# A change to a kernel

A Trainium2 kernel in raw Bass. Each change is traced through the code before it is run; then its result is given, and at the end why.

## The inputs

From the reference program:

~~~python
D_MODEL = 1024
BATCH = 1
SEQ = 512
DEPTH = 1
DSA_HEADS = 8
DSA_HEAD_DIM = 64
DSA_WIDTH = DSA_HEADS * DSA_HEAD_DIM
IDX_HEADS = 8
IDX_DIM = 64
TOPK_MAX = 256
Q_BLOCK = 128
ROPE_THETA = 10000.0
GDN_HEADS = 8
GDN_DK = 64
GDN_DV = 64
GDN_QK_WIDTH = GDN_HEADS * GDN_DK
GDN_V_WIDTH = GDN_HEADS * GDN_DV
CONV_WIDTH = 4
CONV_CH = 2 * GDN_QK_WIDTH + GDN_V_WIDTH
CHUNK = 64
N_GROUPS = 4
EXPERTS_PER_GROUP = 4
N_EXPERTS = N_GROUPS * EXPERTS_PER_GROUP
TOP_K_IN_GROUP = 2
D_EXPERT = 256
NORM_EPS = 1e-6
SPLIT_SIZES = (DSA_WIDTH, DSA_WIDTH, DSA_WIDTH, IDX_HEADS * IDX_DIM, IDX_DIM, IDX_HEADS,
               GDN_QK_WIDTH, GDN_QK_WIDTH, GDN_V_WIDTH, GDN_V_WIDTH, GDN_HEADS, GDN_HEADS,
               D_MODEL, D_MODEL)
D_IN = sum(SPLIT_SIZES)
kernel_name = "hybrid_dsa_gdn_hmoe_block"
_drawn_inputs = setup_inputs
def setup_inputs(seed: int = 0) -> dict:
    key = jax.random.key(seed)
    ks = jax.random.split(key, 26)
    f32 = jnp.float32
    L, D = DEPTH, D_MODEL
    def nrm(k, shape, scale):
        return jax.random.normal(k, shape, f32) * scale
    dt = jax.random.uniform(ks[9], (L, GDN_HEADS), f32, 0.001, 0.1)
    return {
        "x": nrm(ks[0], (BATCH, SEQ, D), 1.0),
        "c": nrm(ks[1], (BATCH, D), 1.0),
        "positions": jnp.tile(jnp.arange(SEQ, dtype=jnp.int32)[None], (BATCH, 1)),
        "w_ada": nrm(ks[2], (L, D, 6 * D), 0.25 * D ** -0.5),
        "b_ada": nrm(ks[3], (L, 6 * D), 0.01),
        "mix_norm_pre": 1.0 + nrm(ks[4], (L, D), 0.02),
        "mix_norm_post": 1.0 + nrm(ks[5], (L, D), 0.02),
        "w_in": nrm(ks[6], (L, D, D_IN), D ** -0.5),
        "conv_w": nrm(ks[7], (L, CONV_WIDTH, CONV_CH), CONV_WIDTH ** -0.5),
        "a_log": jnp.log(jax.random.uniform(ks[8], (L, GDN_HEADS), f32, 1.0, 16.0)),
        "dt_bias": dt + jnp.log(-jnp.expm1(-dt)),
        "gdn_norm": 1.0 + nrm(ks[10], (L, GDN_DV), 0.02),
        "w_branch_dsa": nrm(ks[11], (L, DSA_WIDTH, D), DSA_WIDTH ** -0.5),
        "w_branch_gdn": nrm(ks[12], (L, GDN_V_WIDTH, D), GDN_V_WIDTH ** -0.5),
        "w_out": nrm(ks[13], (L, D, D), D ** -0.5),
        "ffn_norm_pre": 1.0 + nrm(ks[14], (L, D), 0.02),
        "ffn_norm_post": 1.0 + nrm(ks[15], (L, D), 0.02),
        "w_router_group": nrm(ks[16], (L, D, N_GROUPS), D ** -0.5),
        "b_router_group": nrm(ks[17], (L, N_GROUPS), 0.01),
        "w_router_expert": nrm(ks[18], (L, D, N_EXPERTS), D ** -0.5),
        "b_router_expert": nrm(ks[19], (L, N_EXPERTS), 0.01),
        "w_expert_gate": nrm(ks[20], (L, N_EXPERTS, D, D_EXPERT), D ** -0.5),
        "w_expert_up": nrm(ks[21], (L, N_EXPERTS, D, D_EXPERT), D ** -0.5),
        "w_expert_down": nrm(ks[22], (L, N_EXPERTS, D_EXPERT, D), D_EXPERT ** -0.5),
    }
def setup_inputs(seed=0):
    import zlib
    import numpy as np
    out = dict(_drawn_inputs(seed))
    spreads = {}
    factors = {'mix_norm_pre': 3.607,
     'mix_norm_post': 6.695,
     'gdn_norm': 6.878,
     'ffn_norm_post': 8.0,
     'b_router_group': 6.336,
     'b_router_expert': 7.885}
    for name, (base, spread) in spreads.items():
        noise = np.random.default_rng([zlib.crc32(name.encode()), seed]).standard_normal(out[name].shape)
        drawn = base * np.exp(spread * noise) if base else spread * noise
        out[name] = __import__('jax').numpy.asarray(drawn.astype(out[name].dtype))
    for name, factor in factors.items():
        out[name] = (out[name] * factor).astype(out[name].dtype)
    return out
~~~

## The kernel

This version passes the check below. Parts that the changes do not touch are left out, as marked.

~~~python
from contextlib import ExitStack
import numpy as np
import concourse.bass as bass
from concourse import mybir
from concourse.alu_op_type import AluOpType as ALU
F32 = mybir.dt.float32
I32 = mybir.dt.int32
ACT = mybir.ActivationFunctionType
AX = mybir.AxisListType
P = 128
D, T = 1024, 512
KD, TB = D // P, T // P
H, DH = 8, 64
HW = H * DH
NKEEP = 128
NEG = -1e30
FAR = -3e38
# ... lines 18 to 23 stand in the diff
C_IW = C_IK + DH
C_GQ = C_IW + H
C_Z = C_GQ + 3 * HW
C_B = C_Z + HW
C_GA = C_B + 2 * H
C_GB = C_GA + D
# ... lines 30 to 36 stand in the diff
    i = np.arange(P)
    sq = np.zeros((P, N_SQ, P), np.float32)
    sq[:, M_ID] = np.eye(P)
    sq[:, M_UPPER] = i[:, None] <= i[None, :]
# ... lines 41 to 48 left out
    col = np.zeros((P, N_COL), np.float32)
    half = DH // 2
    freq = np.float32(10000.0) ** (-np.arange(0, DH, 2, dtype=np.float32) / np.float32(DH))
    col[:, K_FREQ] = freq[i % half]
    col[:, K_SIGN] = np.where(i % DH < half, -1, 1)
    col[:, K_HALFPI] = np.pi / 2
# ... lines 55 to 60 stand in the diff
def plan_products():
    plan = [(("rows",), "v")]
    for n in range(4):
# ... lines 64 to 66 left out
    for n, it in enumerate(seq):
# ... lines 68 to 102 left out
    for n in range(len(todo) + 2):
# ... lines 104 to 107 left out
        if n >= 2:
            plan.append((("pv",) + todo[n - 2], "v"))
    plan += [(("ot", k, f), "av"[k]) for k in range(2) for f in range(4)]
    for f in range(KD):
# ... lines 112 to 118 stand in the diff
    PLAN = plan_products()
    ORDER = {name: n for n, (name, _) in enumerate(PLAN)}
    TURN, seen = {}, {"v": 0, "a": 0}
# ... lines 122 to 124 left out
    with ExitStack() as ctx:
        def sb(name, shape, dt=F32):
            return ctx.enter_context(nc.sbuf_tensor(name, shape, dt))
        def sem(name):
            return ctx.enter_context(nc.semaphore(name))
        sq = sb("sq", [P, N_SQ, P])
        col = sb("col", [P, N_COL])
        rows = sb("rows", [N_ROWS, P])
        cols = sb("cols", [P, N_ROWS])
        mod = sb("mod", [P, 32])
        modrow = sb("modrow", [1, 2, 512])
        acol = sb("acol", [P, 2, KD])
# ... lines 137 to 143 stand in the diff
        XN = sb("XN", [P, TB, D])
        HT = sb("HT", [P, KD, T])
        QKI = sb("QKI", [P, 12, T])
        KI = sb("KI", [P, T])
        V = sb("V", [P, TB, HW])
        C = sb("C", [P, 12, T])
        SZ = sb("SZ", [P, TB, HW])
        W = sb("W", [P, 3, KD, 512])
        AR = sb("AR", [P, 2, KD, 256])
        g1p = sb("g1p", [P, D])
        g2p = sb("g2p", [P, D])
        IS = sb("IS", [P, 1152])
        IW = sb("IW", [P, 1152])
        sc = sb("sc", [P, 16, 32])
        st = sb("st", [P, 40])
        S = sb("S", [P, 4, DH])
        small = sb("small", [P, TB, 24])
        ps = [ctx.enter_context(nc.psum_tensor(f"ps{n}", [P, 512], F32)) for n in range(BANKS)]
        ident = sq[:, M_ID, :]
        QT, KT, IQ = QKI[:, 0:4, :], QKI[:, 4:8, :], QKI[:, 8:12, :]
# ... lines 164 to 167 left out
        Xf = X[:, :, :].rearrange("p a n -> p (a n)")
        ARf = AR[:, :, :, :].rearrange("p a k n -> p (a k n)")
        raw = IS[:, 0:1024].rearrange("p (a n) -> p a n", n=512)
        acc = V
        consts_in, rows_in, x_in, pos_in, bias_in, small_sem = (sem(n) for n in (
            "consts_in", "rows_in", "x_in", "pos_in", "bias_in", "small_sem"))
        post1_in, post2_in = sem("post1_in"), sem("post2_in")
        weights_in = [sem(f"weights_in{n}") for n in range(3)]
        ada_in = [sem(f"ada_in{n}") for n in range(2)]
# ... lines 177 to 189 stand in the diff
        def product_ready(eng, name):
            eng.wait_ge(product_done, ORDER[name] + 1)
        def took(name, ins):
            who, turn = TURN[name]
            ins.then_inc(vector_took if who == "v" else scalar_took, 1)
# ... lines 195 to 201 left out
        WREADY = {}
# ... lines 203 to 209 left out
        def weights_ready(eng, name):
            slot, v = WREADY[name]
            eng.wait_ge(weights_in[slot], v)
# ... lines 213 to 225 stand in the diff
            def ada(n):
                for k in (2 * n, 2 * n + 1):
                    if k >= 2:
                        sp.wait_ge(ada_used, k - 1)
                    sp.dma_start(AR[:, k % 2], w_ada.rearrange("(k p) n -> p k n", p=P)[:, :, 256 * k:256 * k + 256])\
                      .then_inc(ada_in[k % 2], 16)
            def weights(name):
                i = WAT[name]
                if i >= 3:
                    sp.wait_ge(weights_used, i - 2)
                dst, done = wslot(name), weights_in[i % 3]
# ... lines 237 to 264 left out
            ada(11)
            for name in WBLOCKS[WAT["ga0"]:]:
                weights(name)
# ... lines 268 to 335 stand in the diff
            def link(ins):
                done[0] += 1
                ins.then_inc(pool_step, 1)
# ... lines 339 to 346 stand in the diff
                if n >= 2:
                    pool.wait_ge(s["rope_set"], n - 1)
                pool.tensor_tensor(ropeT[:, n % 2, :], raw[:, n % 2, :], cosT, ALU.mult).then_inc(s["cos_part"], 1)
            for c in range(TB):
# ... lines 351 to 359 left out
                    pool.tensor_tensor(heads(A["KBG"]), of_group(KTOK[:, c, :], g),
                                       scal("nbgc", c, g).unsqueeze(2).to_broadcast([P, 4, DH]), ALU.mult)\
                        .then_inc(s["g_operands"], 1)
                    pool.tensor_tensor(heads(A["VB"]), of_group(VTOK[:, c, :], g),
                                       scal("beta", c, g).unsqueeze(2).to_broadcast([P, 4, DH]), ALU.mult)\
# ... lines 365 to 368 left out
                    pool.tensor_tensor(heads(A["KDEC"]), of_group(KTOK[:, c, :], g),
                                       heads(A["E1"])[:, :, P - 1:P].to_broadcast([P, 4, DH]), ALU.mult)\
                        .then_inc(s["kd_set"], 1)
                    pool.wait_ge(s["kd_set"], u + 1)
                    pool.tensor_tensor(heads(A["E1"]), heads(A["E1"]),
                                       sq[:, M_UPPER, :].unsqueeze(1).to_broadcast([P, 4, P]), ALU.mult)\
                        .then_inc(s["decay_masked"], 1)
                    link(pool.tensor_tensor(heads(A["E2"]), heads(A["E2"]),
                                            sq[:, M_LOWER, :].unsqueeze(1).to_broadcast([P, 4, P]), ALU.mult))
                    pool.tensor_tensor(heads(A["E2"]), heads(A["E2"]),
                                       scal("beta", c, g).unsqueeze(2).to_broadcast([P, 4, P]), ALU.mult)\
                        .then_inc(s["decay_masked"], 1)
                for g in range(2):
                    A = G[g]
                    pool.wait_ge(s["l_set"], 2 * c + g + 1)
                    link(pool.tensor_tensor(heads(A["LM"]), heads(A["E2"]),
                                            sq[:, M_LEVEL, :].unsqueeze(1).to_broadcast([P, 4, P]), ALU.mult))
                    pool.tensor_tensor(heads(A["XL"]), ident.unsqueeze(1).to_broadcast([P, 4, P]), heads(A["LM"]),
                                       ALU.subtract).then_inc(s["x0_set"], 1)
                for lv in range(1, LEVELS):
                    for g in range(2):
# ... lines 390 to 392 left out
                        else:
                            pool.wait_ge(product_done, ORDER[("Y", c, lv - 1, g)] + 1)
# ... lines 395 to 400 stand in the diff
            def link(ins):
                done[0] += 1
                ins.then_inc(scalar_step, 1)
                act.wait_ge(scalar_step, done[0])
# ... lines 405 to 409 left out
            act.dma_start(sq[:, :, :], sq_c.rearrange("p (a n) -> p a n", n=P)).then_inc(consts_in, 16)
            act.dma_start(col[:, :], col_c).then_inc(consts_in, 16)
            act.dma_start(HT[:, 0, :].bitcast(I32), bc(positions, T)).then_inc(pos_in, 16)
# ... lines 413 to 608 left out
            for t in range(TB):
                act.activation(SZ[:, 2:4, :].rearrange("p a n -> p (a n)"), X[:, t, :], ACT.Square,
                               accum_out=ssq[:, t:t + 1]).then_inc(s["mse_done"], 1)
                act.wait_ge(s["mse_done"], t + 1)
            act.activation(rstd, ssq, ACT.Sqrt, bias=col[:, K_EPS:K_EPS + 1], scale=1.0 / D).then_inc(s["mse_root"], 1)
            act.wait_ge(s["xn2_done"], 1)
            for t in range(TB):
                act.activation(XN[:, t, :], X[:, t, :], ACT.Copy, scale=rstd[:, t:t + 1]).then_inc(s["xn_done"], 1)
            for f in range(1, KD, 2):
                name = ("h2", f)
                product_ready(act, name)
                took(name, act.activation(HT[:, f, :], bank(name), ACT.Identity, scale=acol[:, 1, f:f + 1],
                                          bias=mod[:, 16 + f:17 + f]))
            act.wait_ge(s["route_exp"], 1)
# ... lines 623 to 638 stand in the diff
        @block.vector
        def _(dve):
            done = [0]
            def link(ins):
                done[0] += 1
                ins.then_inc(vector_step, 1)
                dve.wait_ge(vector_step, done[0])
            def own(name):
                dve.wait_ge(vector_took, TURN[name][1])
# ... lines 648 to 681 left out
                dve.sem_inc(s["ada_summed"], 1)
# ... lines 683 to 760 left out
            link(dve.tensor_tensor(t3("t3"), small[:, :, 16:24], small_in[:, 92:100].unsqueeze(1).to_broadcast([P, TB, H]),
                                   ALU.add))
            dve.scalar_tensor_tensor(GSC["t0"], GSC["t3"], -1.0, GSC["t3"], ALU.mult, ALU.max).then_inc(s["gate_e"], 1)
            dve.wait_ge(s["gate_exp"], 3)
            link(dve.tensor_scalar(GSC["beta"], GSC["beta"], 1.0, None, ALU.add))
            dve.reciprocal(GSC["beta"], GSC["beta"]).then_inc(s["beg_set"], 1)
            dve.wait_ge(s["gate_ln"], 1)
            link(dve.scalar_tensor_tensor(GSC["t3"], GSC["t3"], 0.0, GSC["t2"], ALU.max, ALU.add))
# ... lines 769 to 771 left out
            took(("gc",), dve.tensor_copy(GSC["gc"], bank(("gc",))[:, 0:32]))
# ... lines 773 to 776 left out
            dve.scalar_tensor_tensor(GSC["nbgc"], GSC["beta"], -1.0, GSC["egc"], ALU.mult, ALU.mult)\
               .then_inc(s["beg_set"], 1)
            link(dve.tensor_scalar(t3("wsc"), small[:, :, 0:8], (H * DH) ** -0.5, None, ALU.mult))
# ... lines 780 to 813 left out
                    dve.tensor_copy(heads(A["LM"]), scal("g", c_, g).unsqueeze(2).to_broadcast([P, 4, P]))\
                       .then_inc(s["diff_set"], 1)
                    product_ready(dve, name)
                    link(dve.tensor_tensor(heads(A["D"]), heads(bank(name)),
                                           scal("gc", c_, g).unsqueeze(2).to_broadcast([P, 4, P]), ALU.subtract))
                    dve.tensor_scalar(A["XU"], A["D"], 0.0, None, ALU.min).then_inc(s["clip_set"], 1)
                    dve.tensor_scalar(A["XL"], A["D"], 0.0, None, ALU.max).then_inc(s["clip_set"], 1)
                    dve.wait_ge(scalar_took, TURN[name][1])
                    rw = slice(64 * g, 64 * g + 64)
                    dve.tensor_tensor(heads(A["QG"])[rw], C[rw, 0:4, c_ * P:(c_ + 1) * P], heads(A["EG"])[rw], ALU.mult)\
# ... lines 824 to 843 left out
                        took(name, dve.tensor_copy(A["D"], bank(name)))
# ... lines 845 to 847 left out
                        took(name, dve.tensor_tensor(A["XL"], A["XL"], bank(name), ALU.subtract))
# ... lines 849 to 851 left out
                    took(name, dve.tensor_copy(A["VN"], bank(name)[:, 0:256]))
# ... lines 853 to 859 left out
                        link(dve.tensor_tensor(S[rw], S[rw], heads(A["EG"])[rw, :, P - 1:P].to_broadcast([64, 4, DH]),
                                               ALU.mult))
# ... lines 862 to 900 left out
            dve.tensor_reduce(GSC["osum"], V[:, :, :].rearrange("p t (h n) -> p (t h) n", n=DH), AX.X, ALU.add)\
# ... lines 902 to 904 left out
            link(dve.tensor_tensor(o4, o4, GSC["orr"].unsqueeze(2).to_broadcast([P, 32, DH]), ALU.mult))
# ... lines 906 to 937 left out
                dve.tensor_tensor(X[:, t, :], X[:, t, :], YS[:, t, :], ALU.add).then_inc(s["x1_done"], 1)
# ... lines 939 to 946 left out
            R = IS[:, 128:1024].rearrange("p (a t n) -> p a t n", t=TB, n=16)
            def b4(ap):
                return ap.unsqueeze(2).to_broadcast([P, TB, 4])
# ... lines 950 to 952 left out
            took(("router",), dve.tensor_tensor(RL, bank(("router",))[:, 0:128].rearrange(
                "p (t n) -> p t n", n=32)[:, :, 0:20], small_in[:, 0:20].unsqueeze(1).to_broadcast([P, TB, 20]), ALU.add))
# ... lines 955 to 964 left out
            dve.tensor_tensor(GSC["t1"][:, 0:16].rearrange("p (t n) -> p t n", n=4), gl, b4(sv(0)), ALU.subtract)\
# ... lines 966 to 975 left out
            dve.tensor_tensor(GSC["t0"][:, 0:4], sv(4), sv(2), ALU.subtract).then_inc(s["route_exp"], 1)
            dve.wait_ge(s["gate_exp"], 5)
            gs = GSC["t2"][:, 0:16].rearrange("p (t n) -> p t n", n=4)
            link(dve.tensor_reduce(sv(6), gs, AX.X, ALU.add))
            link(dve.tensor_scalar(sv(7), GSC["t3"][:, 0:4], 1.0, None, ALU.add))
# ... lines 981 to 1019 stand in the diff
            def begin(name):
                n = at[0]
                assert PLAN[n][0] == name, (PLAN[n], name)
                if n >= BANKS:
                    who, turn = TURN[PLAN[n - BANKS][0]]
                    pe.wait_ge(vector_took if who == "v" else scalar_took, turn)
                return ps[n % BANKS]
            def end(ins):
                ins.then_inc(product_done, 1)
                at[0] += 1
            def mm(o, a, b, first=True, last=True):
                return pe.matmul(o, a, b, start=first, stop=last)
            def taken(name):
                who, turn = TURN[name]
                pe.wait_ge(vector_took if who == "v" else scalar_took, turn)
            def four_transposes(name, src):
                b = begin(name)
                for k in range(4):
                    ins = pe.transpose(b[:, k * P:(k + 1) * P], src(k), ident)
                end(ins)
            def ada(n, k):
# ... lines 1041 to 1047 stand in the diff
                for j in range(4):
                    ins = mm(b[:, j:j + 1], modrow[0:1, k % 2, j * P:(j + 1) * P], ones[0:1, 0:1])
                end(ins)
# ... lines 1051 to 1060 left out
            def used():
                pe.wait_ge(product_done, at[0])
                pe.sem_inc(weights_used, 1)
            pe.wait_ge(rows_in, 64)
            pe.wait_ge(consts_in, 32)
# ... lines 1066 to 1072 stand in the diff
                adac(n, n)
            pe.wait_ge(s["xn_done"], TB)
            for f in range(KD):
# ... lines 1076 to 1083 left out
            for n, it in enumerate(seq):
                kind, m = it
# ... lines 1086 to 1272 left out
            pe.wait_ge(s["xn_done"], 2 * TB)
# ... lines 1274 to 1277 left out
            b = begin(("router",))
            for t in range(TB):
                for k in range(KD):
# ... lines 1281 to 1308 stand in the diff
def kernel(**inputs):
    import numpy as _np
# ... lines 1311 to 1317 stand in the diff
        arrays[f"in_{name}"] = a
        args.append(nc.dram_tensor(f"in_{name}", a.shape, _mybir.dt.from_np(a.dtype), kind="ExternalInput").ap())
    for name, a in zip(("squares", "columns"), constants()):
        arrays[name] = a
        args.append(nc.dram_tensor(name, a.shape, _mybir.dt.float32, kind="ExternalInput").ap())
# ... lines 1323 to 1326 left out
~~~

## The check

Each version is built for the chip and then run in the instruction-level simulator with its race detector on. The run must end, and the outputs must be finite and agree with the reference within bounds. A version can fail by a data race, a semaphore race, a deadlock, NaN or inf, wrong values, a read of memory that it has not written, or a refusal by the build. The simulator fills memory that was never written with NaN and refuses most reads of bytes that still belong to an earlier tile.

## Change 1, to the kernel above

~~~diff
--- before.py
+++ after.py
@@ -18,6 +18,7 @@
 EPS = 1e-6
 NE, DE, NG, EG = 16, 256, 4, 4
 BANKS = 8
+TILES = 2 * T // P + NE - 1
 LEVELS = 7
 C_Q, C_K, C_V, C_IQ = 0, HW, 2 * HW, 3 * HW
 C_IK = 4 * HW
@@ -30,7 +31,9 @@
 (M_ID, M_UPPER, M_HEADS, M_CAUSAL, M_LOWER, M_SWAP, M_LEVEL) = range(7)
 N_SQ = M_LEVEL + LEVELS
 (K_FREQ, K_SIGN, K_HALFPI, K_EPS, K_ONE, K_TIE) = range(6)
-N_COL = K_TIE + 4
+K_TOKEN = K_TIE + 4
+K_ROW = K_TOKEN + TB
+N_COL = K_ROW + 32
 (R_C, R_PRE1, R_PRE2, R_CONV) = (0, KD, 2 * KD, 3 * KD)
 N_ROWS = R_CONV + 4 * 12
 def constants():
@@ -55,6 +58,8 @@
     col[:, K_EPS] = EPS
     col[:, K_ONE] = 1
     col[:, K_TIE:K_TIE + 4] = [4, 3, 2, 1]
+    col[:, K_TOKEN:K_TOKEN + TB] = i[:, None] + P * np.arange(TB)
+    col[:, K_ROW:] = np.arange(32)
     return sq.reshape(P, N_SQ * P), col
 def rotated():
     return [("q", m) for m in range(4)] + [("k", m) for m in range(4)] + [("iq", m) for m in range(4)] + [("ik", 0)]
@@ -112,7 +117,7 @@
         plan += [(("ga", f), "a"), (("ya", f), "v"), (("gb", f), "a"), (("yb", f), "v")]
     plan += [(("y", t, u), "v") for t in range(TB) for u in range(2)]
     plan += [(("h2", f), "va"[f % 2]) for f in range(KD)]
-    plan.append((("router",), "v"))
+    plan += [(("router",), "v"), (("rank",), "v")]
     return plan
 def layer_kernel(nc, x, cond, positions, w_ada, b_ada, mix_pre, mix_post, w_in, conv_w, a_log, dt_bias, gdn_norm,
                  w_bd, w_bg, w_out, ffn_pre, ffn_post, w_rg, b_rg, w_re, b_re, w_eg, w_eu, w_ed, sq_c, col_c, out):
@@ -137,7 +142,6 @@
         ccol = sb("ccol", [P, KD])
         bada = sb("bada", [12, 512])
         ones = sb("ones", [P, P])
-        bsel = sb("bsel", [12, 12, P])
         wroute = sb("wroute", [P, KD, 20])
         small_in = sb("small_in", [P, 20 + 64 + 16])
         X = sb("X", [P, TB, D])
@@ -177,13 +181,13 @@
         product_done, vector_took, scalar_took = sem("product_done"), sem("vector_took"), sem("scalar_took")
         vector_step, scalar_step, pool_step = sem("vector_step"), sem("scalar_step"), sem("pool_step")
         weights_used, ada_used = sem("weights_used"), sem("ada_used")
-        names = ("ones_set bsel_set ccol_done ada_summed modrow_set mod_set stats1 rms1 rstd1 xn_done acol_done h_set "
+        names = ("ones_set  ccol_done ada_summed modrow_set mod_set stats1 rms1 rstd1 xn_done acol_done h_set "
                  "angle_set trig_set raw_set cos_part rope_set v_set small_set conv_raw conv_sum conv_set "
                  "z_set square_set root_set normed tok_set gate_exp gate_e gate_ln gbeta_set gcum_set egc_set beg_set relu_set relu_used scores_set "
                  "diff_set clip_set decay_set eg_set decay_masked qg_set aq_set l_set lm_set x0_set inv_set invt_set y_set "
                  "kd_set nw_set vn_set state_set state_fix o_set g_operands neg_set prob_set pt_set dsa_set gdn_sq gdn_sum gdn_root gdn_r gdn_set "
                  "ot_set sig_set merged_set x_again y_copied y_stat y_root y_set xn2_done h2_set "
-                 "route_exp route_set out_done post_norm mse_done mse_root x1_done").split()
+                 "route_exp route_set out_done post_norm mse_done mse_root x1_done y_sum").split()
         s = {n: sem(n) for n in dict.fromkeys(names)}
         def bank(name):
             return ps[ORDER[name] % BANKS][:, :]
@@ -213,13 +217,83 @@
         Wf = W[:, :, :, :].rearrange("p a k n -> p (a k n)")
         HALF = 3 * KD * 512 // 2
         def expert_gu(slot):
-            return Wf[:, slot * HALF:slot * HALF + KD * 512].rearrange("p (u k f) -> p u k f", u=2, k=KD)
+            return Wf[:, slot * HALF:slot * HALF + KD * 512].rearrange("p (k u f) -> p k u f", u=2, k=KD)
         def expert_d(slot):
             return Wf[:, slot * HALF + KD * 512:(slot + 1) * HALF].rearrange("p (k n) -> p k n", k=2)
         expert_in = [sem(f"expert_in{n}") for n in range(2)]
-        expert_used = [sem(f"expert_used{n}") for n in range(2)]
-        gu_done, silu_done, act_done, down_done, sum_done = (sem(n) for n in (
-            "gu_done", "silu_done", "act_done", "down_done", "sum_done"))
+        rows_gathered = [sem(f"rows_gathered{n}") for n in range(2)]
+        (turned, h_scalar, h_vector, gu_done, silu_done, act_done, act_turned, act_back, down_done, out_scalar,
+         out_vector, tile_stored, table_zero, zeros_set, rows_stored, address_set, scattered, order_in, experts_set,
+         both_in) = (sem(n) for n in (
+            "turned h_scalar h_vector gu_done silu_done act_done act_turned act_back down_done out_scalar "
+            "out_vector tile_stored table_zero zeros_set rows_stored address_set scattered order_in experts_set "
+            "both_in").split())
+        xs_d = nc.dram_tensor("xs_rows", (T, D), F32, kind="Internal").ap()
+        place_d = nc.dram_tensor("place_token", (P * TILES, 1), I32, kind="Internal").ap()
+        yd = nc.dram_tensor("place_rows", (P * TILES, D), F32, kind="Internal").ap()
+        def wait_from(eng, what, value):
+            if not isinstance(value, int) or value > 0:
+                eng.wait_ge(what, value)
+        def steps(eng, step):
+            for j in range(3):
+                step(j, j % 2)
+            pairs = (TILES - 5) // 2
+            with eng.Fori(0, pairs) as i:
+                for k in range(2):
+                    step(i * 2 + (3 + k), (3 + k) % 2)
+            for j in range(3 + 2 * pairs, TILES):
+                step(j, j % 2)
+        Y1 = QKI[:, 0:8, :].rearrange("p (t u) n -> p t (u n)", u=2)
+        Y2 = Wf[:, 0:TB * D].rearrange("p (t n) -> p t n", n=D)
+        GX = V[:, :, :].rearrange("p (s u) n -> p s (u n)", s=2)
+        HX = [C[:, 2 * n:2 * n + 2, :].rearrange("p a (k n) -> p (a k) n", n=P) for n in range(2)]
+        YT = [C[:, 4 + 2 * n:6 + 2 * n, :].rearrange("p a n -> p (a n)") for n in range(2)]
+        SI = [C[:, 8, 256 * n:256 * n + 256] for n in range(2)]
+        AC = [C[:, 9, 256 * n:256 * n + 256] for n in range(2)]
+        ACT_T = [C[:, 10, 256 * n:256 * n + 256] for n in range(2)]
+        eid = sb("eid", [P, 32], I32)
+        address = sb("address", [P, 2 * TB], I32)
+        token = sb("token", [P, TB], I32)
+        order = sb("order", [P, TILES], I32)
+        C_raw = IS[:, 0:2 * 515 + 2]
+        def conv_raw(m):
+            return IS[:, (m % 2) * 516:(m % 2) * 516 + 515]
+        ada_acc = V
+        ada_sum = IW[:, 0:1024].rearrange("p (a n) -> p a n", n=512)
+        cos_out = AR
+        def gspace(g):
+            base = Xf[:, g * 2048:(g + 1) * 2048]
+            b2 = ARf[:, g * 2048:(g + 1) * 2048]
+            b3 = C[:, 8 + 2 * g:10 + 2 * g, :].rearrange("p a n -> p (a n)")
+            return {
+                "E1": base[:, 0:512], "E2": base[:, 512:1024], "XU": base[:, 1024:1536], "XL": base[:, 1536:2048],
+                "D": b2[:, 0:512], "LM": b2[:, 512:1024], "EG": b2[:, 1024:1536],
+                "QG": ARf[:, 1536:2048], "NW": ARf[:, 3584:4096],
+                "KBG": b3[:, 0:256], "VB": b3[:, 256:512], "KDEC": b3[:, 512:768], "VN": b3[:, 768:1024],
+            }
+        G = [gspace(g) for g in range(2)]
+        def heads(ap, n=4):
+            return ap.rearrange("p (h n) -> p h n", h=n)
+        def of_group(ap, g):
+            return ap.rearrange("p (m k n) -> p m k n", k=2, n=DH)[:, :, g, :]
+        def scal(name, c, g):
+            return GSC[name][:, 8 * c + g:8 * c + 8:2]
+        OG = IQ
+        OD = C[:, 0:4, :]
+        OAT, OGT = C[:, 4:8, :], C[:, 8:12, :]
+        MT = QKI[:, 0:8, :]
+        YS = XN
+        SM = [Xf[:, n * 512:(n + 1) * 512] for n in range(3)]
+        PR = [Xf[:, (3 + n) * 512:(4 + n) * 512] for n in range(2)]
+        PT = [Xf[:, (5 + n) * 512:(6 + n) * 512] for n in range(2)]
+        AOFF = {1: 0, 2: 256, 3: 640}
+        def scores(t, b):
+            return t[:, AOFF[b]:AOFF[b] + P * (b + 1)]
+        TODO = [(b, h) for b in range(TB) for h in range(H)]
+        GSC = {n: sc[:, i, :] for i, n in enumerate(
+            "beta g gc egc bgc nbgc t0 t1 t2 t3 osum orr wsc".split())}
+        ssq, rstd = st[:, 0:4], st[:, 4:8]
+        negm, rsum, rinv, rmax = st[:, 8:12], st[:, 12:16], st[:, 16:20], st[:, 20:24]
         block = ctx.enter_context(nc.Block())
         @block.sync
         def _(sp):
@@ -268,68 +342,25 @@
                 if name == "ga1":
                     sp.wait_ge(s["dsa_set"], TB * H)
                     sp.dma_start(X[:, :, :], x.rearrange("(t p) d -> p t d", p=P)).then_inc(s["x_again"], 16)
+            sp.wait_ge(s["xn_done"], 2 * TB)
+            sp.dma_start(xs_d.rearrange("(t p) d -> p t d", p=P), XN[:, :, :]).then_inc(rows_stored, 16)
             sp.wait_ge(weights_used, NW_BLOCKS)
-            def expert(e, slot):
+            sp.wait_ge(experts_set, 1)
+            def expert(j, slot):
+                wait_from(sp, down_done, j - 1)
+                at = slice(j, j + 1) if isinstance(j, int) else bass.ds(j, 1)
+                e = sp.value_load(eid[0:1, at], min_val=0, max_val=NE - 1)
                 gu, dn = expert_gu(slot), expert_d(slot)
-                sp.dma_start(gu[:, 0], w_eg[e].rearrange("(k p) f -> p k f", p=P)).then_inc(expert_in[slot], 16)
-                sp.dma_start(gu[:, 1], w_eu[e].rearrange("(k p) f -> p k f", p=P)).then_inc(expert_in[slot], 16)
-                sp.dma_start(dn, w_ed[e].rearrange("(k p) n -> p k n", p=P)).then_inc(expert_in[slot], 16)
-            for slot in range(2):
-                expert(slot, slot)
-            eg2, eu2, ed2 = (w.rearrange("(i s) a b -> i s a b", s=2) for w in (w_eg, w_eu, w_ed))
-            with sp.Fori(1, NE // 2) as i:
-                for slot in range(2):
-                    sp.wait_ge(expert_used[slot], i)
-                    gu, dn = expert_gu(slot), expert_d(slot)
-                    for u, w in enumerate((eg2, eu2)):
-                        sp.dma_start(gu[:, u], w[bass.ds(i, 1), slot].rearrange("i (k p) f -> p (i k) f", p=P))\
-                          .then_inc(expert_in[slot], 16)
-                    sp.dma_start(dn, ed2[bass.ds(i, 1), slot].rearrange("i (k p) n -> p (i k) n", p=P))\
+                for u, w in enumerate((w_eg, w_eu)):
+                    sp.dma_start(gu[:, :, u, :], w[bass.ds(e, 1)].rearrange("i (k p) f -> p (i k) f", p=P))\
                       .then_inc(expert_in[slot], 16)
+                sp.dma_start(dn, w_ed[bass.ds(e, 1)].rearrange("i (k p) n -> p (i k) n", p=P))\
+                  .then_inc(expert_in[slot], 16)
+            steps(sp, expert)
             for t in range(TB):
                 sp.wait_ge(s["post_norm"], t + 1)
                 sp.dma_start(out[t * P:(t + 1) * P, :], XN[:, t, :]).then_inc(s["out_done"], 16)
             sp.wait_ge(s["out_done"], 16 * TB)
-        yacc = QKI[:, 0:8, :].rearrange("p (t u) n -> p t (u n)", u=2)
-        C_raw = IS[:, 0:2 * 515 + 2]
-        def conv_raw(m):
-            return IS[:, (m % 2) * 516:(m % 2) * 516 + 515]
-        ada_acc = V
-        ada_sum = IW[:, 0:1024].rearrange("p (a n) -> p a n", n=512)
-        cos_out = AR
-        def gspace(g):
-            base = Xf[:, g * 2048:(g + 1) * 2048]
-            b2 = ARf[:, g * 2048:(g + 1) * 2048]
-            b3 = C[:, 8 + 2 * g:10 + 2 * g, :].rearrange("p a n -> p (a n)")
-            return {
-                "E1": base[:, 0:512], "E2": base[:, 512:1024], "XU": base[:, 1024:1536], "XL": base[:, 1536:2048],
-                "D": b2[:, 0:512], "LM": b2[:, 512:1024], "EG": b2[:, 1024:1536],
-                "QG": ARf[:, 1536:2048], "NW": ARf[:, 3584:4096],
-                "KBG": b3[:, 0:256], "VB": b3[:, 256:512], "KDEC": b3[:, 512:768], "VN": b3[:, 768:1024],
-            }
-        G = [gspace(g) for g in range(2)]
-        def heads(ap, n=4):
-            return ap.rearrange("p (h n) -> p h n", h=n)
-        def of_group(ap, g):
-            return ap.rearrange("p (m k n) -> p m k n", k=2, n=DH)[:, :, g, :]
-        def scal(name, c, g):
-            return GSC[name][:, 8 * c + g:8 * c + 8:2]
-        OG = IQ
-        OD = C[:, 0:4, :]
-        OAT, OGT = C[:, 4:8, :], C[:, 8:12, :]
-        MT = QKI[:, 0:8, :]
-        YS = XN
-        SM = [Xf[:, n * 512:(n + 1) * 512] for n in range(3)]
-        PR = [Xf[:, (3 + n) * 512:(4 + n) * 512] for n in range(2)]
-        PT = [Xf[:, (5 + n) * 512:(6 + n) * 512] for n in range(2)]
-        AOFF = {1: 0, 2: 256, 3: 640}
-        def scores(t, b):
-            return t[:, AOFF[b]:AOFF[b] + P * (b + 1)]
-        TODO = [(b, h) for b in range(TB) for h in range(H)]
-        GSC = {n: sc[:, i, :] for i, n in enumerate(
-            "beta g gc egc bgc nbgc t0 t1 t2 t3 osum orr wsc".split())}
-        ssq, rstd = st[:, 0:4], st[:, 4:8]
-        negm, rsum, rinv, rmax = st[:, 8:12], st[:, 12:16], st[:, 16:20], st[:, 20:24]
         @block.gpsimd
         def _(pool):
             done = [0]
@@ -339,8 +370,6 @@
                 pool.wait_ge(pool_step, done[0])
             pool.memset(ones[:, :], 1.0).then_inc(s["ones_set"], 1)
             pool.wait_ge(consts_in, 32)
-            pool.tensor_copy(bsel[:, :, :], sq[0:12, M_ID, 0:12].unsqueeze(2).to_broadcast([12, 12, P]))\
-                .then_inc(s["bsel_set"], 1)
             pool.wait_ge(s["trig_set"], 2)
             for n in range(13):
                 pool.wait_ge(s["raw_set"], n + 1)
@@ -395,6 +424,35 @@
                         pool.tensor_tensor(heads(A["LM"]), heads(A["E2"]),
                                            sq[:, M_LEVEL + lv, :].unsqueeze(1).to_broadcast([P, 4, P]), ALU.mult)\
                             .then_inc(s["lm_set"], 1)
+            pool.memset(order[:, :], 0).then_inc(zeros_set, 1)
+            pool.wait_ge(zeros_set, 1)
+            pool.dma_start(place_d.rearrange("(p j) o -> p (j o)", p=P), order[:, :]).then_inc(table_zero, 16)
+            pool.wait_ge(table_zero, 16)
+            pool.wait_ge(address_set, 2)
+            for k in range(2 * TB):
+                pool.indirect_dma_start(place_d, bass.IndirectOffsetOnAxis(address[:, k:k + 1], 0),
+                                        token[:, k % TB:k % TB + 1], None).then_inc(scattered, 16)
+            pool.wait_ge(scattered, 16 * 2 * TB)
+            pool.dma_start(order[:, :], place_d.rearrange("(p j) o -> p (j o)", p=P)).then_inc(order_in, 16)
+            pool.wait_ge(order_in, 16)
+            pool.wait_ge(rows_stored, 16)
+            for j in range(TILES + 2):
+                if j < TILES:
+                    wait_from(pool, turned, j - 1)
+                    pool.indirect_dma_start(GX[:, j % 2, :], None, xs_d,
+                                            bass.IndirectOffsetOnAxis(order[:, j:j + 1], 0))\
+                        .then_inc(rows_gathered[j % 2], 16)
+                if j >= 2:
+                    k = j - 2
+                    pool.wait_ge(out_scalar, k + 1)
+                    pool.wait_ge(out_vector, k + 1)
+                    pool.dma_start(yd.rearrange("(p j) d -> j p d", j=TILES)[k], YT[k % 2]).then_inc(tile_stored, 16)
+            pool.wait_ge(tile_stored, 16 * TILES)
+            for t in range(TB):
+                for k, dst in enumerate((Y1, Y2)):
+                    n = k * TB + t
+                    pool.indirect_dma_start(dst[:, t, :], None, yd,
+                                            bass.IndirectOffsetOnAxis(address[:, n:n + 1], 0)).then_inc(both_in, 16)
         @block.scalar
         def _(act):
             done = [0]
@@ -623,16 +681,38 @@
             act.activation(GSC["t2"], GSC["t1"], ACT.Exp).then_inc(s["gate_exp"], 1)
             act.wait_ge(s["route_exp"], 2)
             act.activation(GSC["t3"][:, 0:4], GSC["t0"][:, 0:4], ACT.Exp).then_inc(s["gate_exp"], 1)
-            with act.Fori(0, NE // 2) as i:
-                for slot in range(2):
-                    for f in range(2):
-                        act.wait_ge(gu_done, i * 8 + (4 * slot + 2 * f + 1))
-                        act.wait_ge(act_done, i * 4 + (2 * slot + f + 1))
-                        ins = act.activation(SZ[:, f, :], ps[2 * f][:, :], ACT.Silu)
-                        ins.then_inc(silu_done, 1)
-            act.wait_ge(sum_done, 8 * NE + 4)
-            for t in range(TB):
-                act.activation(SZ[:, 2:4, :].rearrange("p a n -> p (a n)"), yacc[:, t, :], ACT.Square,
+            def evacuate_h(j, slot):
+                act.wait_ge(turned, j + 1)
+                wait_from(act, gu_done, j - 1)
+                for k in range(4):
+                    ins = act.activation(HX[slot][:, k, :], ps[0][:, k * P:(k + 1) * P], ACT.Identity,
+                                         scale=acol[:, 1, k:k + 1], bias=mod[:, 16 + k:17 + k])
+                ins.then_inc(h_scalar, 1)
+            def act_back_step(j, slot):
+                act.wait_ge(act_turned, j + 1)
+                wait_from(act, down_done, j - 1)
+                act.activation(ACT_T[slot], ps[4][:, 0:256], ACT.Copy).then_inc(act_back, 1)
+            def evacuate_out(j, slot):
+                act.wait_ge(down_done, j + 1)
+                wait_from(act, tile_stored, (j - 1) * 16)
+                act.activation(YT[slot][:, 0:512], ps[5][:, :], ACT.Copy).then_inc(out_scalar, 1)
+            def step(j, slot):
+                act.wait_ge(gu_done, j + 1)
+                wait_from(act, act_done, j - 1)
+                act.activation(SI[slot], ps[2 + slot][:, 0:256], ACT.Silu).then_inc(silu_done, 1)
+                if not isinstance(j, int) or j >= 1:
+                    act_back_step(j - 1, 1 - slot)
+                if not isinstance(j, int) or j < TILES - 1:
+                    evacuate_h(j + 1, 1 - slot)
+                if not isinstance(j, int) or j >= 1:
+                    evacuate_out(j - 1, 1 - slot)
+            evacuate_h(0, 0)
+            steps(act, step)
+            act_back_step(TILES - 1, (TILES - 1) % 2)
+            evacuate_out(TILES - 1, (TILES - 1) % 2)
+            for t in range(TB):
+                act.wait_ge(s["y_sum"], t + 1)
+                act.activation(SZ[:, 2:4, :].rearrange("p a n -> p (a n)"), Y1[:, t, :], ACT.Square,
                                accum_out=ssq[:, t:t + 1]).then_inc(s["mse_done"], 1)
                 act.wait_ge(s["mse_done"], TB + t + 1)
             act.activation(rstd, ssq, ACT.Sqrt, bias=col[:, K_EPS:K_EPS + 1], scale=1.0 / D).then_inc(s["mse_root"], 1)
@@ -981,39 +1061,83 @@
             link(dve.tensor_tensor(sv(8), sv(6), sv(7), ALU.mult))
             link(dve.reciprocal(sv(8), sv(8)))
             link(dve.tensor_tensor(sv(9), sv(8), GSC["t3"][:, 0:4], ALU.mult))
-            link(dve.tensor_tensor(h1, h1, b4(sv(8)), ALU.mult))
-            link(dve.tensor_tensor(h2, h2, b4(sv(9)), ALU.mult))
-            link(dve.tensor_tensor(h1, h1, h2, ALU.add))
-            dg = IW[:, 64:128].rearrange("p (g e t) -> p t g e", g=4, e=4)
-            link(dve.tensor_tensor(dg, ghot.unsqueeze(3).to_broadcast([P, TB, 4, 4]),
-                                   h1.unsqueeze(2).to_broadcast([P, TB, 4, 4]), ALU.mult))
-            link(dve.memset(yacc[:, :, :], 0.0))
-            dgates = IW[:, 64:128].rearrange("p (i n) -> p i n", n=8)
-            gate_now = st[:, 32:40]
-            dve.sem_inc(act_done, 2)
-            dve.sem_inc(sum_done, 4)
-            with dve.Fori(0, NE // 2) as i:
-                dve.tensor_copy(gate_now.unsqueeze(1), dgates[:, bass.ds(i, 1), :]).then_inc(s["route_set"], 1)
-                dve.wait_ge(s["route_set"], i + 1)
-                for slot in range(2):
-                    for f in range(2):
-                        dve.wait_ge(gu_done, i * 8 + (4 * slot + 2 * f + 2))
-                        dve.wait_ge(silu_done, i * 4 + (2 * slot + f + 1))
-                        dve.tensor_tensor(C[:, 2 * slot + f, :], SZ[:, f, :], ps[2 * f + 1][:, :], ALU.mult)\
-                           .then_inc(act_done, 1)
-                    for t in range(TB):
-                        for u in range(2):
-                            n = 2 * t + u
-                            dve.wait_ge(down_done, i * 16 + (8 * slot + n + 1))
-                            y = yacc[:, t, 512 * u:512 * u + 512]
-                            dve.scalar_tensor_tensor(y, ps[4 + n % 4][:, :], gate_now[:, 4 * slot + t:4 * slot + t + 1],
-                                                     y, ALU.mult, ALU.add).then_inc(sum_done, 1)
-                dve.wait_ge(sum_done, i * 16 + 20)
+            o1, o2, both, pos = (IW[:, 64 * n:64 * n + 64].rearrange("p (t n) -> p t n", n=NE) for n in (1, 2, 3, 4))
+            for dst, hot in ((o1, h1), (o2, h2)):
+                link(dve.tensor_tensor(dst.rearrange("p t (g e) -> p t g e", e=4),
+                                       ghot.unsqueeze(3).to_broadcast([P, TB, 4, 4]),
+                                       hot.unsqueeze(2).to_broadcast([P, TB, 4, 4]), ALU.mult))
+            dve.tensor_tensor(both, o1, o2, ALU.add).then_inc(s["route_set"], 1)
+            product_ready(dve, ("rank",))
+            rk = bank(("rank",))
+            incl = rk[:, 0:64].rearrange("p (t n) -> p t n", n=NE)
+            count = IW[:, 320:336]
+            sums = [IW[:, 336:352], IW[:, 352:368]]
+            tiles = IW[:, 368:384]
+            link(dve.tensor_copy(count, rk[:, 64:80]))
+            link(dve.tensor_scalar(tiles, count, 0.0, None, ALU.is_gt))
+            for k in range(1, T // P):
+                link(dve.scalar_tensor_tensor(tiles, count, float(P * k), tiles, ALU.is_gt, ALU.add))
+            link(dve.tensor_copy(sums[0], tiles))
+            for k in range(4):
+                a, b, w = sums[k % 2], sums[1 - k % 2], 1 << k
+                link(dve.tensor_copy(b[:, 0:w], a[:, 0:w]))
+                link(dve.tensor_tensor(b[:, w:NE], a[:, w:NE], a[:, 0:NE - w], ALU.add))
+            ends = sums[0]
+            cmp = IS[:, 0:512].rearrange("p (j n) -> p j n", n=NE)
+            rowj = col[:, K_ROW:K_ROW + 32]
+            link(dve.tensor_tensor(cmp, ends.unsqueeze(1).to_broadcast([P, 32, NE]),
+                                   rowj.unsqueeze(2).to_broadcast([P, 32, NE]), ALU.is_le))
+            e_of = IW[:, 384:416]
+            link(dve.tensor_reduce(e_of, cmp, AX.X, ALU.add))
+            dve.tensor_scalar(eid[:, :], e_of, float(NE - 1), None, ALU.min).then_inc(experts_set, 1)
+            link(dve.tensor_tensor(tiles, ends, tiles, ALU.subtract))
+            link(dve.tensor_scalar(pos, incl, float(P), -float(P * TILES - 1), ALU.is_gt, ALU.mult))
+            over = IW[:, 448:512].rearrange("p (t n) -> p t n", n=NE)
+            for k in range(2, T // P):
+                link(dve.tensor_scalar(over, incl, float(P * k), -float(P * TILES - 1), ALU.is_gt, ALU.mult))
+                link(dve.tensor_tensor(pos, pos, over, ALU.add))
+            link(dve.scalar_tensor_tensor(pos, incl, float(TILES), pos, ALU.mult, ALU.add))
+            took(("rank",), dve.scalar_tensor_tensor(pos, pos, -float(TILES),
+                                                     tiles.unsqueeze(1).to_broadcast([P, TB, NE]), ALU.add, ALU.add))
+            own(("rank",))
+            fad = IW[:, 512:520]
+            for n, o in enumerate((o1, o2)):
+                link(dve.tensor_tensor(over, o, pos, ALU.mult))
+                link(dve.tensor_reduce(fad[:, TB * n:TB * n + TB], over, AX.X, ALU.add))
+            dve.tensor_copy(token[:, :], col[:, K_TOKEN:K_TOKEN + TB]).then_inc(address_set, 1)
+            dve.tensor_copy(address[:, :], fad).then_inc(address_set, 1)
+            def evacuate_h(j, slot):
+                dve.wait_ge(turned, j + 1)
+                wait_from(dve, gu_done, j - 1)
+                for k in range(4, KD):
+                    ins = dve.tensor_scalar(HX[slot][:, k, :], ps[1][:, (k - 4) * P:(k - 3) * P], acol[:, 1, k:k + 1],
+                                            mod[:, 16 + k:17 + k], ALU.mult, ALU.add)
+                ins.then_inc(h_vector, 1)
+            def evacuate_out(j, slot):
+                dve.wait_ge(down_done, j + 1)
+                wait_from(dve, tile_stored, (j - 1) * 16)
+                dve.tensor_copy(YT[slot][:, 512:1024], ps[6][:, :]).then_inc(out_vector, 1)
+            def step(j, slot):
+                dve.wait_ge(silu_done, j + 1)
+                wait_from(dve, act_turned, j - 1)
+                dve.tensor_tensor(AC[slot], SI[slot], ps[2 + slot][:, 256:512], ALU.mult).then_inc(act_done, 1)
+                if not isinstance(j, int) or j < TILES - 1:
+                    evacuate_h(j + 1, 1 - slot)
+                if not isinstance(j, int) or j >= 1:
+                    evacuate_out(j - 1, 1 - slot)
+            evacuate_h(0, 0)
+            steps(dve, step)
+            evacuate_out(TILES - 1, (TILES - 1) % 2)
+            dve.wait_ge(both_in, 16 * 2 * TB)
+            for t in range(TB):
+                link(dve.tensor_scalar(Y1[:, t, :], Y1[:, t, :], sv(8)[:, t:t + 1], None, ALU.mult))
+                dve.scalar_tensor_tensor(Y1[:, t, :], Y2[:, t, :], sv(9)[:, t:t + 1], Y1[:, t, :], ALU.mult, ALU.add)\
+                   .then_inc(s["y_sum"], 1)
             dve.wait_ge(s["mse_root"], 2)
             link(dve.reciprocal(rstd, rstd))
             for t in range(TB):
-                link(dve.scalar_tensor_tensor(yacc[:, t, :], yacc[:, t, :], rstd[:, t:t + 1], g2p[:, :], ALU.mult, ALU.mult))
-                dve.tensor_tensor(XN[:, t, :], X[:, t, :], yacc[:, t, :], ALU.add).then_inc(s["post_norm"], 1)
+                link(dve.scalar_tensor_tensor(Y1[:, t, :], Y1[:, t, :], rstd[:, t:t + 1], g2p[:, :], ALU.mult, ALU.mult))
+                dve.tensor_tensor(XN[:, t, :], X[:, t, :], Y1[:, t, :], ALU.add).then_inc(s["post_norm"], 1)
         @block.tensor
         def _(pe):
             at = [0]
@@ -1041,7 +1165,7 @@
                 b = begin(("ada", n))
                 pe.wait_ge(s["ada_summed"], n + 1)
                 mm(b[:, :], ones[:, :], ada_sum[:, n % 2, :], True, False)
-                end(mm(b[:, :], bsel[:, n, :], bada[:, :], False, True))
+                end(mm(b[:, :], sq[0:12, M_ID, n:n + 1].to_broadcast([12, P]), bada[:, :], False, True))
             def adac(n, k):
                 b = begin(("adac", n))
                 taken(("ada", n))
@@ -1066,7 +1190,6 @@
             b = begin(("rows",))
             end(pe.transpose(b[:, 0:N_ROWS], rows[:, :], sq[0:N_ROWS, M_ID, 0:N_ROWS]))
             pe.wait_ge(s["ones_set"], 1)
-            pe.wait_ge(s["bsel_set"], 1)
             pe.wait_ge(bias_in, 16)
             for n in range(4):
                 ada(n, n)
@@ -1281,28 +1404,63 @@
                     ins = mm(b[:, 32 * t:32 * t + 20], HT[:, k, t * P:(t + 1) * P], wroute[:, k, :], k == 0, k == KD - 1)
             end(ins)
             taken(("router",))
-            with pe.Fori(0, NE // 2) as i:
-                for slot in range(2):
-                    pe.wait_ge(expert_in[slot], i * 48 + 48)
-                    gu, dn = expert_gu(slot), expert_d(slot)
-                    for f in range(2):
-                        for u in range(2):
-                            pe.wait_ge(act_done, i * 4 + (2 * slot + f + 1))
-                            for k in range(KD):
-                                ins = mm(ps[2 * f + u][:, :], gu[:, u, k, f * P:(f + 1) * P], HT[:, k, :],
-                                         k == 0, k == KD - 1)
-                            ins.then_inc(gu_done, 1)
-                    pe.wait_ge(act_done, i * 4 + (2 * slot + 4))
-                    for t in range(TB):
-                        for u in range(2):
-                            n = 2 * t + u
-                            pe.wait_ge(sum_done, i * 16 + (8 * slot + n + 1))
-                            for k in range(2):
-                                ins = mm(ps[4 + n % 4][:, :], C[:, 2 * slot + k, t * P:(t + 1) * P],
-                                         dn[:, k, 512 * u:512 * u + 512], k == 0, k == 1)
-                            ins.then_inc(down_done, 1)
-                    pe.wait_ge(down_done, i * 16 + (8 * slot + 8))
-                    pe.sem_inc(expert_used[slot], 1)
+            b = begin(("rank",))
+            pe.wait_ge(s["route_set"], 1)
+            both = IW[:, 192:256].rearrange("p (t n) -> p t n", n=NE)
+            for t in range(TB):
+                for k in range(t + 1):
+                    mm(b[:, NE * t:NE * t + NE], sq[:, M_UPPER, :] if k == t else ones[:, :], both[:, k, :],
+                       k == 0, k == t)
+            for k in range(TB):
+                ins = mm(b[:, 64:80], ones[:, :], both[:, k, :], k == 0, k == TB - 1)
+            end(ins)
+            taken(("rank",))
+            def turn_rows(j, slot):
+                n = j // 2 if isinstance(j, int) else None
+                pe.wait_ge(rows_gathered[slot], 16 * (j // 2 + 1) if n is not None else (j - slot) * 8 + 16)
+                wait_from(pe, h_scalar, j)
+                wait_from(pe, h_vector, j)
+                for k in range(KD):
+                    ins = pe.transpose(ps[k // 4][:, (k % 4) * P:(k % 4 + 1) * P], GX[:, slot, k * P:(k + 1) * P], ident)
+                ins.then_inc(turned, 1)
+            def gate_up(j, slot):
+                pe.wait_ge(expert_in[slot], 48 * (j // 2 + 1) if isinstance(j, int) else (j - slot) * 24 + 48)
+                pe.wait_ge(h_scalar, j + 1)
+                pe.wait_ge(h_vector, j + 1)
+                wait_from(pe, act_done, j - 1)
+                gu = expert_gu(slot)
+                for k in range(KD):
+                    ins = mm(ps[2 + slot][:, :], HX[slot][:, k, :], gu[:, k].rearrange("p u f -> p (u f)"),
+                             k == 0, k == KD - 1)
+                ins.then_inc(gu_done, 1)
+            def turn_act(j, slot):
+                pe.wait_ge(act_done, j + 1)
+                wait_from(pe, act_back, j)
+                for k in range(2):
+                    ins = pe.transpose(ps[4][:, k * P:(k + 1) * P], AC[slot][:, k * P:(k + 1) * P], ident)
+                ins.then_inc(act_turned, 1)
+            def down(j, slot):
+                pe.wait_ge(act_back, j + 1)
+                wait_from(pe, out_scalar, j)
+                wait_from(pe, out_vector, j)
+                dn = expert_d(slot)
+                for u in range(2):
+                    for k in range(2):
+                        ins = mm(ps[5 + u][:, :], ACT_T[slot][:, k * P:(k + 1) * P], dn[:, k, 512 * u:512 * u + 512],
+                                 k == 0, k == 1)
+                ins.then_inc(down_done, 1)
+            def step(j, slot):
+                gate_up(j, slot)
+                if not isinstance(j, int) or j >= 1:
+                    turn_act(j - 1, 1 - slot)
+                if not isinstance(j, int) or j < TILES - 1:
+                    turn_rows(j + 1, 1 - slot)
+                if not isinstance(j, int) or j >= 1:
+                    down(j - 1, 1 - slot)
+            turn_rows(0, 0)
+            steps(pe, step)
+            turn_act(TILES - 1, (TILES - 1) % 2)
+            down(TILES - 1, (TILES - 1) % 2)
 _INS = ['x', 'c', 'positions', 'w_ada', 'b_ada', 'mix_norm_pre', 'mix_norm_post', 'w_in', 'conv_w', 'a_log', 'dt_bias',
         'gdn_norm', 'w_branch_dsa', 'w_branch_gdn', 'w_out', 'ffn_norm_pre', 'ffn_norm_post', 'w_router_group',
         'b_router_group', 'w_router_expert', 'b_router_expert', 'w_expert_gate', 'w_expert_up', 'w_expert_down']
@@ -1311,7 +1469,7 @@
     import concourse.bacc as _bacc
     from concourse import mybir as _mybir
     from concourse.bass_utils import run_bass_kernel_spmd as _run
-    nc = _bacc.Bacc("TRN2", target_bir_lowering=False, num_devices=1, dynamic_dma_scratch_size=1024)
+    nc = _bacc.Bacc("TRN2", target_bir_lowering=False, num_devices=1, dynamic_dma_scratch_size=4096)
     arrays, args = {}, []
     for name in _INS:
         a = _np.ascontiguousarray(_np.asarray(inputs[name])[0])
~~~

### Trace

1. Hunks in order.
 - Constants: `TILES = 8 + 15 = 23`; 36 new columns in `col`.
 - Plan: adds `("rank",)`.
 - Allocation: removes `bsel` and its semaphore; adds `eid`, `address`, `token`, `order`, DRAM `xs_d`, `place_d`, `yd`.
 - Views: `GX` on `V`; `HX`, `YT`, `SI`, `AC`, `ACT_T` on `C`; `Y1` on `QKI`; `Y2` on `W`.
 - SP: stores `XN`, loads weights by expert index.
 - Pool: table, scatters, gathers, tile stores, final gathers.
 - ACT, DVE, PE: pipeline over 23 tiles on banks 0 to 6.
 - Biases: a broadcast of `sq` replaces `bsel`.
 - Build: scratch goes from 1024 to 4096.

2. Space. `bsel` gave back 12*128*4 = 6144 bytes per partition. The new tensors take 128 + 32 + 16 + 92 = 268, and `col` grows by 144. Even with 3072 bytes more scratch per partition the total falls.

3. The bias operand: `sq[0:12, M_ID, n:n+1].to_broadcast([12, P])` has K = 12 and M = 128, all columns equal to identity column n. The product gives row n of `bada` on every partition. `pe.wait_ge(consts_in, 32)` precedes it.

4. Routing arithmetic. `both` is IW 192:256 on both engines. `M_UPPER` is one for k <= m, so the product gives an inclusive rank, with earlier blocks added through `ones`. With q = (rank-1)//128, the place should be (rank-1-128q)*23 + start + q. The code forms 23*rank - 23 - q*(128*23-1) + start, which is equal. The tile total is at most floor((1024 + 16*127)/128) = 23. The prefix sum ends in `sums[0]` after four rounds, and `ends - tiles` gives each start. Spare tiles clamp to expert 15 and token 0, so they stay finite.

5. Does `cmp` in IS 0:512 destroy something needed later? `h1`, `h2` and `ghot` are consumed by `o1` and `o2` first. `sv(8)` and `sv(9)` are read at the end, and the definition of `sv` is left out, so this cannot be settled from the printed lines.

6. Loop shape. `steps` runs j = 0, 1, 2, then `pairs = 9` trips with j = 3 to 20, then 21 and 22. At j = 3, slot 1, `(j - slot) * 8 + 16` = 32, the second gather of that slot. `(j - slot) * 24 + 48` = 96, its second weight set. At j = 20, slot 0: 176 = 16*11 and 528 = 48*11. All counts match.

7. Deadlock? PE step j runs gate_up(j), turn_act(j-1), turn_rows(j+1), down(j-1). ACT step j gives silu(j), act_back(j-1), h(j+1), out(j-1). DVE gives act(j), h(j+1), out(j-1). `turn_rows(j+1)` needs h counts j+1, supplied in step j-1. `down(j-1)` needs `act_back >= j`, supplied before ACT waits for `turned`. Pool gather j needs `turned >= j-1`, and its preceding store j-3 needs outputs from step j-2. SP load j needs `down_done >= j-1`, from PE step j-1. No cycle closes.

8. Buffers and banks. Banks 0 and 1 are rewritten after `h_scalar` and `h_vector`. Bank 2+slot is rewritten after `act_done >= j-1`, and ACT and DVE read it in turn through `silu_done`. Bank 4 waits for `act_back`; banks 5 and 6 wait for the output counts. `HX` waits for `gu_done >= j-1`, `AC` for `act_turned`, `ACT_T` for `down_done`. `GX[j%2]` is refilled after `turned >= j-1`. These close.

9. Table traffic. `table_zero` orders the zero fill before the scatters. Eight scatters of unique places share `scattered`, but the only wait is the total, 128. They write disjoint rows of `place_d` with no order needed. The read back into `order` follows that total, and `rows_stored` covers `xs_d`. The gathers use one semaphore per slot, and gather j+2 is issued only after gather j was consumed, so only one is in flight per semaphore.

10. Tile stores. Pool issues `pool.dma_start(yd..., YT[k % 2]).then_inc(tile_stored, 16)` after only `out_scalar >= k+1` and `out_vector >= k+1`. Does anything hold store 1 until store 0 has landed? For j = 1, `wait_from(act, tile_stored, (j - 1) * 16)` has value 0 and emits nothing; the DVE twin is the same. So output 1 is produced in the other buffer, and no `tile_stored` wait holds store 1 until store 0 has landed.

11. At j = 2 both engines wait for `tile_stored >= 16` before overwriting `YT[0]`. That is meant to mean "store 0 landed". By then stores 0 and 1 have both been allowed to issue, with 32 possible increments. The Trainium skill's DMA page says that a DMA's 16 increments come from engines finishing independently, and that two DMAs in flight sharing a semaphore can let an early threshold pass before the first has landed. If both were in flight, eight from store 0 and eight from store 1 would meet 16.

12. Is there another order that saves it? Both stores are on the Pool queue, but the same page says DMAs through one engine or queue are not ordered in completion. Pool's gather between them waits for `turned`, not for a store. The next threshold is 32 at j = 3; the loop repeats the form up to j = 22. The final `pool.wait_ge(tile_stored, 16 * TILES)` is a total and is sound. The intermediate waits are not totals.

13. Final part. `both_in` is awaited only at its total, 128. `Y2` in W is written after all stores, hence after all `down` products and weight loads. `Y1` scaling and sum are linked, and ACT waits for `y_sum`. This closes.

14. Weighing. Index arithmetic, bank reuse and progress all hold on the printed lines. The one open fault is the shared `tile_stored` with waits at partial totals, while `rows_gathered` and `expert_in` are split per slot. If different increments can satisfy the wait at 16, that is a semaphore race, with an overwrite of `YT[0]` under store 0 as its consequence. The forecast is that the race detector meets this wait first. The remaining doubt is whether the detector treats stores on one Pool queue as ordered.

Verdict before the run: it fails with a semaphore race (chance of passing: 32 in 100).

### Result

The version failed with a semaphore race.

~~~text
SemaphoreRace: Activation (I-1749) waits for semaphore $218 tile_stored >= 336, which can be met by Pool (I-738) (incremented it to 336) and also by Pool (I-741) (incremented it to 352): on hardware the wait may pass after either.
~~~

## Trying a fix

Steps 10 to 12 found this fault. Activation's 336 is evacuate_out(22)'s (22 - 1) * 16; Pool's 336 and 352 are the full counts after stores 20 and 21. The vector twin shares it. One semaphore per YT slot is needed, as rows_gathered has.

~~~diff
--- before.py
+++ after.py
@@ -223,9 +223,10 @@
         expert_in = [sem(f"expert_in{n}") for n in range(2)]
         rows_gathered = [sem(f"rows_gathered{n}") for n in range(2)]
+        tile_stored = [sem(f"tile_stored{n}") for n in range(2)]
         (turned, h_scalar, h_vector, gu_done, silu_done, act_done, act_turned, act_back, down_done, out_scalar,
-         out_vector, tile_stored, table_zero, zeros_set, rows_stored, address_set, scattered, order_in, experts_set,
+         out_vector, table_zero, zeros_set, rows_stored, address_set, scattered, order_in, experts_set,
          both_in) = (sem(n) for n in (
             "turned h_scalar h_vector gu_done silu_done act_done act_turned act_back down_done out_scalar "
-            "out_vector tile_stored table_zero zeros_set rows_stored address_set scattered order_in experts_set "
+            "out_vector table_zero zeros_set rows_stored address_set scattered order_in experts_set "
             "both_in").split())
         xs_d = nc.dram_tensor("xs_rows", (T, D), F32, kind="Internal").ap()
@@ -447,6 +448,8 @@
                     pool.wait_ge(out_scalar, k + 1)
                     pool.wait_ge(out_vector, k + 1)
-                    pool.dma_start(yd.rearrange("(p j) d -> j p d", j=TILES)[k], YT[k % 2]).then_inc(tile_stored, 16)
-            pool.wait_ge(tile_stored, 16 * TILES)
+                    pool.dma_start(yd.rearrange("(p j) d -> j p d", j=TILES)[k], YT[k % 2])\
+                        .then_inc(tile_stored[k % 2], 16)
+            pool.wait_ge(tile_stored[0], 16 * ((TILES + 1) // 2))
+            pool.wait_ge(tile_stored[1], 16 * (TILES // 2))
             for t in range(TB):
                 for k, dst in enumerate((Y1, Y2)):
@@ -695,5 +698,5 @@
             def evacuate_out(j, slot):
                 act.wait_ge(down_done, j + 1)
-                wait_from(act, tile_stored, (j - 1) * 16)
+                wait_from(act, tile_stored[slot], 16 * (j // 2) if isinstance(j, int) else (j - slot) * 8)
                 act.activation(YT[slot][:, 0:512], ps[5][:, :], ACT.Copy).then_inc(out_scalar, 1)
             def step(j, slot):
@@ -1116,5 +1119,5 @@
             def evacuate_out(j, slot):
                 dve.wait_ge(down_done, j + 1)
-                wait_from(dve, tile_stored, (j - 1) * 16)
+                wait_from(dve, tile_stored[slot], 16 * (j // 2) if isinstance(j, int) else (j - slot) * 8)
                 dve.tensor_copy(YT[slot][:, 512:1024], ps[6][:, :]).then_inc(out_vector, 1)
             def step(j, slot):
~~~

Store j in a slot follows out_scalar and out_vector j+1, hence both engines' waits on that slot's earlier stores, so its increments come after those waits. At j = 22 the count is 176, eleven even stores; final totals are 192 and 176. In the loop (j - slot) * 8 gives 16 at j = 2. One semaphore is added. The remaining risk is a fault elsewhere in this large change that the race hid. Chance of passing: 80 in 100.

The patched version passed the check.

The pass confirms that the race on `tile_stored` is gone and that the run ended with outputs within bounds; the patched version was not run on a chip. The patch cures the fault. Stores from the two slots may still overlap, and nothing of the change is given up. The printed lines show no other place to mend: `scattered` and `both_in` are awaited only at their totals.

## Why change 1 failed

The rule, which rests on the Trainium skill's DMA page, is that, while a DMA that a wait counts may still be in flight, a DMA that the wait does not count may share the semaphore only if its increments are ordered after the wait or after the increments that the wait counts. Otherwise the increments of two DMAs in flight can together meet the count before the earlier one has landed. Before the change these lines had no tile stores: expert outputs were summed in SBUF under `sum_done`, which compute instructions raise.

A chip could be harmed, by the same page: the 16 engines finish independently, so `YT[0]` could be overwritten under a store and wrong rows reach `yd`.

The trace in hindsight. The forecast before the run was right. Steps 10 and 11 name the one semaphore and the partial threshold, but for stores 0 and 1; the message shows the race for stores 20 and 21.

Step 12, "the loop repeats the form up to j = 22", is false: the `Fori` covers steps 3 to 20, hence outputs 2 to 19. Outputs 20 and 21 are in the straight steps 21 and 22, and output 22 follows them.

Step 14, "the race detector meets this wait first", spoken of the wait at 16, is false: the message names the wait at output 22.

The result settles step 14's doubt for stores 20 and 21: on the one Pool queue they are not taken as ordered in completion. Step 5 rested on left-out lines; the patched version passed with `cmp` in place.

To carry over. Then give each slot its own semaphore, or issue the next store only after the earlier one has landed.
